# A change to a kernel

A Trainium2 kernel in raw Bass. Each change is traced through the code before it is run; then its result is given, and at the end why.

## The inputs

From the reference program:

~~~python
D_MODEL = 1024
BATCH = 1
SEQ = 256
DEPTH = 2
HEAD_DIM = 64
N_MIX_HEADS = D_MODEL // HEAD_DIM
A_Q_HEADS = N_MIX_HEADS // 2
A_KV_HEADS = 2
B_Q_HEADS = N_MIX_HEADS - A_Q_HEADS
B_KV_HEADS = 2
MIX_WIDTH = (A_Q_HEADS + B_Q_HEADS) * HEAD_DIM
QA_W = A_Q_HEADS * HEAD_DIM
KVA_W = A_KV_HEADS * HEAD_DIM
QB_W = B_Q_HEADS * HEAD_DIM
KVB_W = B_KV_HEADS * HEAD_DIM
IN_WIDTH = QA_W + 2 * KVA_W + QB_W + 2 * KVB_W
SPLITS = [QA_W, QA_W + KVA_W, QA_W + 2 * KVA_W, QA_W + 2 * KVA_W + QB_W,
          QA_W + 2 * KVA_W + QB_W + KVB_W]
BLOCK = 128
WINDOW = 128
GRID_W = 64
ROPE_THETA = 10000.0
ROPE_FREQS = HEAD_DIM // 4
PEER_HEADS = 8
PEER_NKEYS = 128
PEER_EXPERTS = PEER_NKEYS * PEER_NKEYS
PEER_DKEY = 256
PEER_TOPK = 16
PEER_CHUNK = 128
DEEPNORM_ALPHA = (2.0 * DEPTH) ** 0.25
DEEPNORM_BETA = (8.0 * DEPTH) ** -0.25
LN_EPS = 1e-5
RMS_EPS = 1e-6
NEG_INF = -1e30
DEPTH_2 = 1
MEM_LEN = 256
CONV_WIDTH = D_MODEL // 2
CONV_K = 3
ATT_HEADS = 8
KV_GROUPS = 2
def setup_inputs(seed=0):
    out = dict(first_inputs(seed))
    for name, value in second_inputs(seed + 1).items():
        if name != "x":
            out[name + "_2"] = value
    return out
def setup_inputs(seed=0):
    import zlib
    import numpy as np
    out = dict(_drawn_inputs(seed))
    spreads = {}
    factors = {'qn_g': 8.0,
     'kn_g': 7.188,
     'sink': 8.0,
     'gn_a_g': 3.714,
     'gn_b_g': 5.013,
     'pe_kc_2': 7.963}
    for name, (base, spread) in spreads.items():
        noise = np.random.default_rng([zlib.crc32(name.encode()), seed]).standard_normal(out[name].shape)
        drawn = base * np.exp(spread * noise) if base else spread * noise
        out[name] = __import__('jax').numpy.asarray(drawn.astype(out[name].dtype))
    for name, factor in factors.items():
        out[name] = (out[name] * factor).astype(out[name].dtype)
    return out
~~~

## The kernel

This version passes the check below. Parts that the changes do not touch are left out, as marked.

~~~python
import math
import numpy as np
import concourse.bass as bass
from concourse import mybir
from contextlib import ExitStack
P = 128
D = 1024
S = 256
DEPTH = 2
KB = D // P
TT = S // P
HD = 64
CW = 256
CHUNK = KB * CW
N_IN, N_O, N_WQ = 6, 4, 8
NK = 128
QW = CHUNK // 4
NPAIR = NK // 2
PH, TOPK = 8, 16
N_CONV, N_PROJ2 = 6, 6
P2W = 1304
NCMP = 15
# ... lines 23 to 28 left out
ARENA = NK * S
# ... lines 30 to 32 left out
def build(nc, A, out):
    F32, U32, I32, F32R = mybir.dt.float32, mybir.dt.uint32, mybir.dt.int32, mybir.dt.float32r
    ALU, ACT, AX = mybir.AluOpType, mybir.ActivationFunctionType, mybir.AxisListType
    MUL, ADD, SUB, MAX = ALU.mult, ALU.add, ALU.subtract, ALU.max
    ctx = ExitStack()
    with ctx:
        def sb(name, shape, dt=F32):
            return ctx.enter_context(nc.sbuf_tensor(name, shape, dt))
        def sem(name):
            return ctx.enter_context(nc.semaphore(name))
        arena = sb("arena", [P, ARENA])
# ... lines 44 to 54 left out
        ring = sb("ring", [P, 2, CHUNK])
        h = sb("h", [P, TT, D])
        wh = sb("wh", [P, 4, QW], F32R)
        wl = sb("wl", [P, 4, QW], F32R)
# ... lines 59 to 65 left out
        iota = sb("iota", [P, P])
        iota16 = sb("iota16", [P, TOPK])
# ... lines 68 to 77 left out
        qTc = region(28672, 2, S)
        scc = region(29184, 4, NK)
        scr = region(29696, 4, NK)
        s16 = region(30208, PH, 4 * TOPK)
        i16 = region(30720, PH, 4 * TOPK)
# ... lines 83 to 85 left out
        cand = peer_k[:, 0:2, :].rearrange("p t (i k) -> p t i k", i=1)[:, :, 0, :]
        candr = peer_k[:, 2:4, :].rearrange("p t (i k) -> p t i k", i=1)[:, :, 0, :]
        oneh = peer_k[:, 4:6, :].rearrange("p a b -> p (a b)").rearrange("p (a b) -> p a b", b=TOPK)
        t16 = sb("t16", [P, TT * TOPK])
        p16 = sb("p16", [P, TT * TOPK], U32)
        pj = sb("pj", [P, 2, TT * TOPK], U32)
        pf = sb("pf", [P, 2, TT * TOPK])
        sel = sb("sel", [P, 3, TT, PH * TOPK])
        selT = sb("selT", [P, 3, S])
# ... lines 95 to 101 stand in the diff
            return PS[:, 2 * s:2 * s + 2, :].rearrange("p a b -> p (a b)")
        acc = PS[:, 4:8, :].rearrange("p (t c) n -> p t (c n)", t=TT)
        chunk_in = [sem(f"chunk_in{s}") for s in (0, 1)]
        high_ready = [sem(f"high_ready{q}") for q in range(4)]
        parts_ready = [sem(f"parts_ready{q}") for q in range(4)]
        parts_free = [sem(f"parts_free{q}") for q in range(4)]
        xh_ready = [sem(f"xh_ready{s}") for s in (0, 1)]
        chunk_free = [sem(f"chunk_free{s}") for s in (0, 1)]
        act_full = [sem(f"act_full{s}") for s in (0, 1)]
        dve_full = [sem(f"dve_full{s}") for s in (0, 1)]
        slot_free = [sem(f"slot_free{s}") for s in (0, 1)]
# ... lines 113 to 124 left out
        sinkarg_ready, sinkexp_ready = sem("sinkarg_ready"), sem("sinkexp_ready")
        vals_ready = sem("vals_ready")
# ... lines 127 to 134 stand in the diff
        acc_ready = sem("acc_ready")
        h_ready = sem("h_ready")
# ... lines 137 to 148 left out
        dve_own, act_own, pool_own = sem("dve_own"), sem("act_own"), sem("pool_own")
# ... lines 150 to 199 left out
        qxT = region(4096, KB, S)
        kxT = region(6144, KB, S)
        vx = region(8192, TT, D)
# ... lines 203 to 206 left out
        def _(sp):
            def stream(src, n):
                with sp.Fori(0, n // 2) as i:
                    for s in (0, 1):
                        sp.wait_ge(chunk_free[s], 1)
                        sp.sem_inc(chunk_free[s], -1)
                        sp.dma_start(ring[:, s, :], src(2 * i + s)).then_inc(chunk_in[s], 16)
            def gain(at, *rows, block2=False):
                sp.wait_ge(gain_free[at], 1)
                sp.sem_inc(gain_free[at], -1)
                dst = (gains0, gains1, gains2)[at + block2 * at]
                for i, g in enumerate(rows):
                    sp.dma_start(dst[:, i, 0:g.shape[-1]],
                                 g.partition_broadcast(P)).then_inc(gain_in[2 * at + i], 16)
            for s in (0, 1):
                sp.sem_inc(chunk_free[s], 1)
            gain(0, A["ln_in_g"], A["ln_in_b"])
            with sp.Fori(0, DEPTH) as l:
# ... lines 225 to 227 left out
                sp.dma_start(ropeA[:, :, :, :], A["c_ropeA"]).then_inc(rope_in, 16)
                gain(1, A["gn_g"][l])
                sp.dma_start(biasB[:, :, :, :], A["c_biasB"]).then_inc(bias_in, 16)
                sp.wait_ge(keys_free, 1)
                sp.sem_inc(keys_free, -1)
                sp.dma_start(peer_k[:, :, :], A["peer_keys"][l]).then_inc(keys_in, 16)
# ... lines 234 to 241 left out
            gain(1, A["norm_mix_pre_2"], block2=True)
            stream(lambda c: A["w_in_2"][c], N_CONV + N_PROJ2)
            gain(0, A["norm_attn_out_2"])
            stream(lambda c: A["w1_2"][c], 8)
            gain(1, A["norm_mix_post_2"], block2=True)
            stream(lambda c: A["w_out_2"][c], 4)
            gain(0, A["norm_x_pre_2"])
            stream(lambda c: A["w_q_x_2"][c], 4)
            gain(1, A["norm_mem_2"], block2=True)
            stream(lambda c: A["w_kv_x_2"][c], 8)
            gain(0, A["norm_x_post_2"])
            stream(lambda c: A["w_o_x_2"][c], 4)
            gain(1, A["norm_ffn_pre_2"], block2=True)
            stream(lambda c: A["w_gate_up_2"][c], NFB)
            gain(0, A["norm_ffn_post_2"])
            stream(lambda c: A["w_down_2"][c], NFB // 2 - 1)
            sp.wait_ge(chunk_free[0], 1)
            sp.sem_inc(chunk_free[0], -1)
            sp.dma_start(ring[:, 0, :], A["w_down_2"][NFB // 2 - 1]).then_inc(chunk_in[0], 16)
# ... lines 261 to 265 left out
        def _(pool):
            def own(ins):
                ins.then_inc(pool_own, 1)
                pool.wait_ge(pool_own, 1)
                pool.sem_inc(pool_own, -1)
# ... lines 271 to 288 left out
            power(TT)
# ... lines 290 to 307 stand in the diff
                power(16)
                power(16)
                low_parts(N_O)
                power(TT)
                low_parts(N_WQ)
# ... lines 313 to 327 stand in the diff
            for i, (dst, src) in enumerate((
                    (causal[:, :, :], A["c_causal"]), (cmpbias[:, :, :], A["c_cmpbias"]),
                    (cmpmask[:, :, :], A["c_cmpmask"]), (hmask[:, :], A["c_hmask"]),
                    (peT[:, :, :], A["pe_2"]), (convw[:, :, :], A["conv_2"]),
                    (w2k[:, :, :, :], A["w2_2"]), (invf[:, :], A["c_invf"].partition_broadcast(P)))):
                pool.dma_start(dst, src).then_inc(consts_in[i], 16)
            pool.dma_start(pos_f[:, :].bitcast(I32), A["pos_2"]).then_inc(consts_in[8], 16)
# ... lines 335 to 341 left out
            pool.dma_start(memr[:, :, :], A["mem_2"][0].rearrange("(t p) d -> p t d", p=P)).then_inc(mem_in, 16)
# ... lines 343 to 352 left out
        def _(pe):
# ... lines 354 to 356 left out
            def transposes(s, full, pairs):
                pe.wait_ge(slot_free[s], 1)
                pe.sem_inc(slot_free[s], -1)
                for dst, src in pairs:
                    n = src.shape[0]
                    last = pe.transpose(dst, src, ident[0:n, 0:n])
                last.then_inc(full[s], 1)
            def to_xT(src):
# ... lines 365 to 370 left out
            def rows_by_chunk(s, full, width=CW):
                pe.wait_ge(slot_free[s], 1)
                pe.sem_inc(slot_free[s], -1)
                for q in range(4):
                    pe.wait_ge(parts_ready[q], 1)
                    pe.sem_inc(parts_ready[q], -1)
                    for t in range(TT):
                        for k in range(2):
                            for i, (x, w) in enumerate(((xh, wh), (xh, wl), (xl, wh))):
                                last = pe.matmul(PS[:, 2 * s + t, 0:width], x[:, 2 * q + k, t * P:(t + 1) * P],
# ... lines 381 to 404 left out
            def attention(units, score, sums=None, value=None):
# ... lines 406 to 420 left out
                for u in range(units):
# ... lines 422 to 433 left out
                    for r in range(4):
                        for o, v in value(u, s, r):
                            for st in range(TT):
                                last = pe.matmul(o, prT[:, u % 2, 2 * r + st, :], v(st), start=st == 0,
# ... lines 438 to 441 left out
            with pe.Fori(0, DEPTH):
                to_xT(h)
                loop2(N_IN, rows_by_chunk, dve_full)
                for ab in (1, 0):
                    pe.wait_ge(src_ready, 1)
                    pe.sem_inc(src_ready, -1)
                    for t in range(TT):
                        src = proj[:, t, 768:1408] if ab else qkr[:, t, :]
# ... lines 450 to 465 left out
                with pe.Fori(0, N_WQ // 2) as i:
                    for s in (0, 1):
# ... lines 468 to 471 left out
                        for t in range(TT):
                            for p in range(2):
                                last = pe.matmul(PS[:, 2, (2 * t + p) * NK:(2 * t + p + 1) * NK],
                                                 qTc[:, p, t * P:(t + 1) * P],
                                                 peer_k[:, 2 * i + s, p * NK:(p + 1) * NK], start=True, stop=True)
                        last.then_inc(dve_full[1], 1)
                pe.wait_ge(keys_in, 16)
                pe.sem_inc(keys_in, -16)
                def experts():
                    for j in range(2):
                        pe.wait_ge(slot_free[j], 1)
                        pe.sem_inc(slot_free[j], -1)
                        for q in (2 * j, 2 * j + 1):
                            pe.wait_ge(parts_ready[q], 1)
                            pe.sem_inc(parts_ready[q], -1)
                            for k in range(4):
                                at = 4 * (q % 2) + k
                                for i, (w, x) in enumerate(((wh, xh), (wh, xl), (wl, xh))):
                                    last = pe.matmul(PS[:, 2 * j, 0:S], w[:, q, k * P:(k + 1) * P], x[:, at, :],
                                                     start=at + i == 0, stop=at + i == 9)
                            if q % 2 == 0:
                                last.then_inc(parts_free[q], 1)
                        last.then_inc(act_full[j], 1)
# ... lines 495 to 498 left out
                for t in range(TT):
                    transposes(t, dve_full, [(ps2(t)[:, i * P:(i + 1) * P], sel[:, i, t, :]) for i in range(3)])
                with pe.Fori(0, S // 8):
# ... lines 502 to 515 stand in the diff
                                  start=True, stop=False)
                def weigh(end=False):
                    for j in range(2):
                        pe.wait_ge(wst_ready[j], 1)
                        pe.sem_inc(wst_ready[j], -1)
                        for c in range(2):
                            q = 2 * j + c
                            pe.wait_ge(parts_ready[q], 1)
                            pe.sem_inc(parts_ready[q], -1)
                            for t in range(TT):
                                for i, (x, w) in enumerate(((0, wh), (0, wl), (1, wh))):
                                    last = pe.matmul(acc[:, t, c * 512:(c + 1) * 512],
                                                     wst[x][:, j, t * P:(t + 1) * P], w[:, q, :],
                                                     start=False, stop=end and j == 1 and i == 2)
                            if c == 0:
                                last.then_inc(parts_free[q], 1)
                        last.then_inc(wst_used[j], 1)
# ... lines 533 to 546 left out
            for kv in range(2):
# ... lines 548 to 551 left out
                for c in range(4):
# ... lines 553 to 555 left out
                    for hb in range(2):
                        for j in range(8):
                            last = pe.matmul(PS[:, 2 * kv + hb, 0:2 * NCMP],
                                             ring[:, s, j * CW + hb * P:j * CW + (hb + 1) * P],
                                             kblk[:, kv, 8 * c + j, :], start=c + j == 0, stop=c + j == 10)
                    if c < 3:
                        last.then_inc(chunk_free[s], 1)
# ... lines 563 to 573 left out
            for g in range(2):
                for hb in range(2):
                    last = pe.matmul(PS[0:NCMP, 0, g * HD:(g + 1) * HD], hidT[:, 0, hb, g * NCMP:(g + 1) * NCMP],
# ... lines 577 to 580 left out
            for hb in range(2):
                last = pe.matmul(PS[0:120, 2, 0:HD], hidx[:, hb, :], w2k[:, 1, hb, :], start=hb == 0, stop=hb == 1)
# ... lines 583 to 645 left out
            for c in range(NFB // 2):
# ... lines 647 to 649 left out
                for b in range(2):
                    for t in range(TT):
                        for q in range(2):
                            last = pe.matmul(acc[:, t, q * 512:(q + 1) * 512], ffT[:, 2 * c + b, t * P:(t + 1) * P],
                                             ring[:, s, b * D + q * 512:b * D + (q + 1) * 512],
                                             start=c + b == 0, stop=c + b == NFB // 2, skip_group_check=True)
                if c == NFB // 2 - 1:
                    last.then_inc(acc_ready, 1)
                else:
                    last.then_inc(chunk_free[s], 1)
        @block.scalar
        def _(act):
            def high(s, q):
# ... lines 663 to 667 left out
                act.activation(wh[:, q, :], ring[:, s, q * QW:(q + 1) * QW], ACT.Copy).then_inc(high_ready[q], 1)
            def high_parts(n, between=None, result=None):
                for q in range(4):
                    high(0, q)
                if between:
                    between()
                def chunk(c, s):
                    for q in range(3):
                        high(s, q)
                    if result:
                        result(c - 1, 1 - s)
                    high(s, 3)
                with act.Fori(0, n // 2 - 1) as i:
                    chunk(2 * i + 1, 1)
                    chunk(2 * i + 2, 0)
# ... lines 683 to 693 stand in the diff
                    act.wait_ge(act_full[t], 1)
                    act.sem_inc(act_full[t], -1)
                    act.activation(xh[:, k0:k0 + nk, t * P:(t + 1) * P],
                                   ps2(t)[:, 0:nk * P].rearrange("p (k n) -> p k n", k=nk),
                                   ACT.Copy).then_inc(xh_ready[t], 1)
            def halves(s):
                return PS[:, 2 * s:2 * s + 2, 0:CW]
# ... lines 701 to 720 left out
            act.dma_start(h[:, :, :], A["x"][0].rearrange("(t p) d -> p t d", p=P)).then_inc(x_in, 16)
            act.dma_start(qkg[:, :, :], A["qk_g"].partition_broadcast(P)).then_inc(consts_in[20], 16)
            act.dma_start(sinks[:, :, :], A["sink"].partition_broadcast(P)).then_inc(consts_in[21], 16)
            for q in range(4):
                act.sem_inc(parts_free[q], 1)
            with act.Fori(0, DEPTH):
                high_parts(N_IN, to_xT)
                for ab in (1, 0):
                    for t in range(TT):
                        evac(t, qkT[:, ab, 0:5, t * P:(t + 1) * P],
# ... lines 731 to 741 stand in the diff
                    high(s, 0)
# ... lines 743 to 758 left out
                experts(NPAIR - 1, 1)
                expert(NPAIR - 1, 1, 0)
                expert(NPAIR - 1, 1, 1)
                act.drain().then_inc(gelu_done, 1)
# ... lines 763 to 768 stand in the diff
                act.wait_ge(ang_ready, 1)
# ... lines 770 to 779 left out
            for kv in range(2):
                act.wait_ge(act_full[kv], 1)
                act.sem_inc(act_full[kv], -1)
                act.sem_inc(chunk_free[1], 1)
# ... lines 784 to 788 left out
            act.wait_ge(act_full[0], 1)
            act.sem_inc(act_full[0], -1)
            act.activation(kcT[0:HD, 0:NCMP], PS[0:HD, 0, 0:NCMP], ACT.Copy)
            act.activation(kcT[HD:P, NCMP:2 * NCMP], PS[HD:P, 0, 0:NCMP], ACT.Copy).then_inc(slot_free[0], 1)
# ... lines 793 to 795 left out
            evac(0, prT_c[0:120, :, :], PS[0:120, 0, 0:2 * P].rearrange("p (t n) -> p t n", t=TT))
            act.wait_ge(var2_ready, 1)
            act.sem_inc(var2_ready, -1)
# ... lines 799 to 813 stand in the diff
            high_parts(NFB, to_xT, silu)
        @block.vector
        def _(dve):
            def own(ins):
                ins.then_inc(dve_own, 1)
                dve.wait_ge(dve_own, 1)
                dve.sem_inc(dve_own, -1)
            def bc(ap, *shape):
                return ap.to_broadcast([P, *shape])
            def power(n, scale, eps, sums):
                dve.tensor_scalar(ve[:, 0:n], sums, scale, eps, MUL, ADD).then_inc(var_ready, 1)
                dve.wait_ge(rstd_ready, 1)
                dve.sem_inc(rstd_ready, -1)
            def layer_norm(src, dst, at):
# ... lines 828 to 837 left out
                dve.wait_ge(gain_in[2 * at], 16)
                dve.sem_inc(gain_in[2 * at], -16)
                dve.wait_ge(gain_in[2 * at + 1], 16)
                dve.sem_inc(gain_in[2 * at + 1], -16)
# ... lines 842 to 846 left out
                dve.sem_inc(gain_free[at], 1)
            def rms_norm(src, dst, at, width=D):
# ... lines 849 to 853 left out
                dve.wait_ge(gain_in[2 * at], 16)
                dve.sem_inc(gain_in[2 * at], -16)
# ... lines 856 to 859 left out
                dve.sem_inc(gain_free[at], 1)
            def residual_rms(src, at):
                rms_norm(src, tmp1, at)
                own(dve.tensor_tensor(h[:, :, :], h[:, :, :], tmp1[:, :, :], ADD))
            def take_rows(s):
# ... lines 865 to 870 stand in the diff
                    dve.sem_inc(xh_ready[t], -1)
                    dve.tensor_tensor(xl[:, k0:k0 + nk, t * P:(t + 1) * P],
                                      ps2(t)[:, 0:nk * P].rearrange("p (k n) -> p k n", k=nk),
                                      xh[:, k0:k0 + nk, t * P:(t + 1) * P].bitcast(F32), SUB
# ... lines 875 to 905 left out
            def shift(u, s, biased=None, scale=1.0, sink=None):
# ... lines 907 to 919 left out
                dve.tensor_tensor(shf[:, b, :, :], shf[:, b, :, :], bc(mx[:, b, :].unsqueeze(2), 4, S),
                                  SUB).then_inc(shifted_ready, 1)
                if sink is not None:
                    dve.tensor_tensor(snk[:, b, :], sink, mx[:, b, :], SUB).then_inc(sinkarg_ready, 1)
# ... lines 924 to 936 left out
            with dve.Fori(0, DEPTH) as l:
                dve.sem_inc(src_ready, 1)
                dve.sem_inc(arena_free, 1)
# ... lines 940 to 945 stand in the diff
                                        ).then_inc(slot_free[s], 1)
                own(dve.engine_nop())
# ... lines 948 to 969 left out
                for ab in range(2):
                    at = 640 if ab == 0 else 1408
# ... lines 972 to 1010 left out
                own(dve.tensor_tensor(o_all[:, :, :], o_all[:, :, :], bc(gains1[:, 0, :].unsqueeze(1), TT, D), MUL))
                dve.sem_inc(gain_free[1], 1)
                dve.sem_inc(src_ready, 1)
# ... lines 1014 to 1019 stand in the diff
                                                 PS[:, 2 * s:2 * s + 2, 0:CW], MUL,
                                                 ADD).then_inc(slot_free[s], 1)
                own(dve.engine_nop())
                layer_norm(h, h, 1)
                dve.sem_inc(src_ready, 1)
# ... lines 1025 to 1030 stand in the diff
                        dve.sem_inc(slot_free[1], 1)
                        for a in range(4):
                            dve.max(s16c[:, a, 0:8], scc[:, a, :])
                        own(dve.engine_nop())
# ... lines 1035 to 1040 left out
                        own(dve.engine_nop())
                        for a in range(4):
                            dve.max_index(i16c[:, a, 8:16], s16c[:, a, 8:16], scr[:, a, :])
                        own(dve.engine_nop())
# ... lines 1045 to 1084 stand in the diff
                own(dve.tensor_reduce(gsm[:, :], g3, AX.X, ADD))
                own(dve.reciprocal(gsm[:, :], gsm[:, :]))
                own(dve.tensor_tensor(g3, g3, bc(gsm[:, :].unsqueeze(2), TT * PH, TOPK), MUL))
                dve.sem_inc(src_ready, 1)
                for t in range(TT):
                    dve.wait_ge(dve_full[t], 1)
                    dve.sem_inc(dve_full[t], -1)
                    dve.tensor_copy(selT[:, :, t * P:(t + 1) * P],
                                    ps2(t)[:, 0:3 * P].rearrange("p (i n) -> p i n", i=3)).then_inc(slot_free[t], 1)
                own(dve.engine_nop())
# ... lines 1095 to 1150 stand in the diff
                for j in range(2):
                    stage(0, j)
                    low(0, 2 * j)
                    low(0, 2 * j + 1)
# ... lines 1155 to 1157 left out
                weights(NPAIR - 1, 1)
                for j in range(2):
# ... lines 1160 to 1165 stand in the diff
            dve.sem_inc(arena_free, 1)
            dve.sem_inc(arena_free2, 1)
# ... lines 1168 to 1196 left out
                dve.tensor_scalar(rope2[:, 1, :, c], a3[:, 6, :, :], 1.0 if half else -1.0, None, MUL)
            own(dve.engine_nop())
            with dve.Fori(0, N_CONV // 2) as i:
                for s in (0, 1):
                    take_rows(s)
                    dve.tensor_copy(convT[:, bass.ds(4 * i + 2 * s, 2), :],
                                    PS[:, 2 * s:2 * s + 2, 0:S]).then_inc(slot_free[s], 1)
            with dve.Fori(0, (N_PROJ2 - 2) // 2) as i:
                for s in (0, 1):
                    take_rows(s)
# ... lines 1207 to 1212 stand in the diff
                                ).then_inc(slot_free[s], 1)
            own(dve.engine_nop())
# ... lines 1215 to 1302 left out
            for t, s in ((0, 1), (1, 0)):
# ... lines 1304 to 1308 left out
                dve.tensor_tensor(o_all[:, t, 0:512].rearrange("p (h d) -> p h d", d=HD),
                                  PS[:, 2 * s, :].rearrange("p (h d) -> p h d", d=HD),
                                  bc(dn_c[:, t, :].unsqueeze(2), 8, HD), MUL).then_inc(slot_free[s], 1)
# ... lines 1312 to 1339 left out
            low_xT(4, 4)
# ... lines 1341 to 1346 stand in the diff
                                        ).then_inc(slot_free[s], 1)
                own(dve.engine_nop())
# ... lines 1349 to 1352 left out
            dve.sem_inc(src_ready, 1)
# ... lines 1354 to 1361 stand in the diff
                                  ps2(s).rearrange("p (r d) -> p r d", r=4),
                                  bc(den[:, t, :].unsqueeze(2), 4, S), MUL).then_inc(slot_free[s], 1)
# ... lines 1364 to 1371 left out
            low_xT()
# ... lines 1373 to 1378 stand in the diff
                                      MUL).then_inc(slot_free[s], 1)
                    own(dve.engine_nop())
# ... lines 1381 to 1464 left out
~~~

## The check

Each version is built for the chip and then run in the instruction-level simulator with its race detector on. The run must end, and the outputs must be finite and agree with the reference within bounds. A version can fail by a data race, a semaphore race, a deadlock, NaN or inf, wrong values, a read of memory that it has not written, or a refusal by the build. The simulator fills memory that was never written with NaN and refuses most reads of bytes that still belong to an earlier tile. The race detector takes semaphore waits and drains, with what follows from them, as order. Queue order serves between TensorE's matmuls and transposes, except in the row-tile case below; on another engine it does not order a compute instruction's write after an earlier compute instruction's read, whatever the distance. It also counts as data races, when nothing orders them, two engines on one PSUM bank and 32-partition quadrant, reads included; two matmuls from different row tiles of one tiling mode into one bank and quadrant; and two Pool instructions in which different Q7 cores both read or both write the same 16 partitions, the cores being counted from each operand's start partition. A wait on an engine's compute instruction covers its earlier compute instructions. Most reads of SBUF or PSUM bytes last written under another tensor's name are refused, padding included.

## Change 1, to the kernel above

~~~diff
--- before.py
+++ after.py
@@ -95,7 +95,7 @@
         gsm = sb("gsm", [P, TT * PH])
         ohA = gains0[:, 0, :].rearrange("p (s n k) -> p s n k", s=2, n=4)
         ohB = gains0[:, 1, :].rearrange("p (s n k) -> p s n k", s=2, n=4)
-        key2 = sb("key2", [P, 2, 4])
+        gst = sb("gst", [P, 4 * NK])
         wst = [m[:, 0:2, :] for m in (xh, xl)]
         PS = ctx.enter_context(nc.psum_tensor("PS", [P, 8, 512], F32))
         def ps2(s):
@@ -127,8 +127,9 @@
         evac_done = sem("evac_done")
         oneh_ready = sem("oneh_ready")
         choices_ready = sem("choices_ready")
-        key2_ready = [sem(f"key2_ready{s}") for s in (0, 1)]
-        key2_used = [sem(f"key2_used{s}") for s in (0, 1)]
+        gates_ready, gates_used = sem("gates_ready"), sem("gates_used")
+        oneh_used = sem("oneh_used")
+        gates_done = sem("gates_done")
         routing_done = sem("routing_done")
         wst_ready = [sem(f"wst_ready{s}") for s in (0, 1)]
         wst_used = [sem(f"wst_used{s}") for s in (0, 1)]
@@ -290,18 +291,11 @@
             def low_parts(n):
                 with pool.Fori(0, n // 2):
                     for s in (0, 1):
-                        for q in range(4):
+                        for q in range(3):
                             pool.wait_ge(high_ready[q], 1)
                             pool.sem_inc(high_ready[q], -1)
-                            low = pool.tensor_tensor(wl[:, q, :], ring[:, s, q * QW:(q + 1) * QW],
-                                                     wh[:, q, :].bitcast(F32), SUB)
-                            if q < 3:
-                                low.then_inc(parts_ready[q], 1)
-                        low.then_inc(pool_own, 1)
-                        pool.wait_ge(pool_own, 1)
-                        pool.sem_inc(pool_own, -1)
-                        pool.sem_inc(parts_ready[3], 1)
-                        pool.sem_inc(chunk_free[s], 1)
+                            pool.tensor_tensor(wl[:, q, :], ring[:, s, q * QW:(q + 1) * QW],
+                                               wh[:, q, :].bitcast(F32), SUB).then_inc(parts_ready[q], 1)
             with pool.Fori(0, DEPTH):
                 low_parts(N_IN)
                 power(20)
@@ -313,15 +307,13 @@
                 low_parts(NPAIR)
                 pool.wait_ge(choices_ready, 1)
                 pool.sem_inc(choices_ready, -1)
+                av = arena[:, :].rearrange("p (e n) -> p n e", n=S)
                 with pool.Fori(0, S // 8) as i:
-                    for s in (0, 1):
-                        pool.wait_ge(key2_used[s], 1)
-                        pool.sem_inc(key2_used[s], -1)
-                        own(pool.tensor_copy(key2[:, s, :], selT[:, 1, bass.ds(8 * i + 4 * s, 4)]))
-                        for n in range(4):
-                            last = pool.tensor_scalar(ohB[:, s, n, :], iota[:, :], key2[:, s, n:n + 1], None,
-                                                      ALU.is_equal)
-                        last.then_inc(key2_ready[s], 1)
+                    pool.wait_ge(gates_ready, 1)
+                    pool.sem_inc(gates_ready, -1)
+                    a = av[:, bass.ds(8 * i, 4), :]
+                    pool.tensor_tensor(a, a, gst[:, :].rearrange("p (n e) -> p n e", n=4),
+                                       MUL).then_inc(gates_used, 1)
                 power(TT)
             pool.wait_ge(arena_free2, 1)
             pool.sem_inc(arena_free2, -1)
@@ -502,14 +494,12 @@
                     for s in (0, 1):
                         pe.wait_ge(oneh_ready, 1)
                         pe.sem_inc(oneh_ready, -1)
-                        pe.wait_ge(key2_ready[s], 1)
-                        pe.sem_inc(key2_ready[s], -1)
                         pe.wait_ge(slot_free[s], 1)
                         pe.sem_inc(slot_free[s], -1)
                         for n in range(4):
                             last = pe.matmul(PS[:, 2 * s, n * P:(n + 1) * P], ohA[:, s, n, :], ohB[:, s, n, :],
                                              start=True, stop=True)
-                        last.then_inc(dve_full[s], 1)
+                        last.then_inc((act_full[0], dve_full[1])[s], 1)
                 for t in range(TT):
                     for c in range(2):
                         pe.matmul(acc[:, t, c * 512:(c + 1) * 512], identa[:, :], h[:, t, c * 512:(c + 1) * 512],
@@ -683,11 +673,12 @@
                 chunk(n - 1, 1)
                 if result:
                     result(n - 1, 1)
-            def evac(s, dst, src, parts=False):
+            def evac(s, dst, src, parts=None):
                 act.wait_ge(act_full[s], 1)
                 act.sem_inc(act_full[s], -1)
-                if parts:
+                if parts is not None:
                     act.sem_inc(parts_free[3], 1)
+                    act.sem_inc(chunk_free[parts], 1)
                 act.activation(dst, src, ACT.Copy).then_inc(slot_free[s], 1)
             def to_xT(nk=KB, k0=0):
                 for t in range(TT):
@@ -731,11 +722,13 @@
                              ps2(t)[:, 0:640].rearrange("p (k n) -> p k n", k=5))
                 attention(8, lambda u: SQ if u < 4 else 1.0, lambda u: u >= 4)
                 high_parts(N_O, to_xT)
-                high_parts(N_WQ, to_xT, lambda c, s: evac(0, qTc[:, :, :], halves(0), True))
+                high_parts(N_WQ, to_xT, lambda c, s: evac(0, qTc[:, :, :], halves(0), s))
                 def expert(c, s, j):
                     act.wait_ge(act_full[j], 1)
                     act.sem_inc(act_full[j], -1)
                     act.sem_inc(parts_free[2 * j + 1], 1)
+                    if j == 1:
+                        act.sem_inc(chunk_free[s], 1)
                     act.activation(arena[:, bass.ts(2 * c + j, S)], PS[:, 2 * j, 0:S],
                                    ACT.Gelu).then_inc(slot_free[j], 1)
                 def experts(c, s):
@@ -763,6 +756,21 @@
                 act.wait_ge(smarg_ready, 1)
                 act.sem_inc(smarg_ready, -1)
                 act.activation(sel[:, 2, :, :], sel[:, 2, :, :], ACT.Exp).then_inc(smexp_ready, 1)
+                act.sem_inc(gates_used, 1)
+                with act.Fori(0, S // 8):
+                    act.wait_ge(act_full[0], 1)
+                    act.sem_inc(act_full[0], -1)
+                    act.sem_inc(oneh_used, 1)
+                    act.wait_ge(gates_used, 1)
+                    act.sem_inc(gates_used, -1)
+                    act.activation(gst[:, :], PS[:, 0, :], ACT.Copy).then_inc(act_own, 1)
+                    act.wait_ge(act_own, 1)
+                    act.sem_inc(act_own, -1)
+                    act.sem_inc(gates_ready, 1)
+                    act.sem_inc(slot_free[0], 1)
+                act.wait_ge(gates_used, 1)
+                act.sem_inc(gates_used, -1)
+                act.sem_inc(gates_done, 1)
                 high_parts(NPAIR)
             def to_xT_and_trig():
                 to_xT()
@@ -799,15 +807,16 @@
             act.activation(ss[:, :], ss[:, :], ACT.Sqrt).then_inc(std2_ready, 1)
             attention(8, lambda u: 1.0)
             high_parts(4, lambda: to_xT(nk=4, k0=4))
-            high_parts(4, to_xT, lambda c, s: evac(s, qxT[:, bass.ds(2 * c, 2), :], halves(s), True))
-            high_parts(4, to_xT, lambda c, s: evac(s, kxT[:, bass.ds(2 * c, 2), :], halves(s), True))
-            high_parts(4, None, lambda c, s: evac(s, vx[:, :, bass.ds(CW * c, CW)], halves(s), True))
+            high_parts(4, to_xT, lambda c, s: evac(s, qxT[:, bass.ds(2 * c, 2), :], halves(s), s))
+            high_parts(4, to_xT, lambda c, s: evac(s, kxT[:, bass.ds(2 * c, 2), :], halves(s), s))
+            high_parts(4, None, lambda c, s: evac(s, vx[:, :, bass.ds(CW * c, CW)], halves(s), s))
             attention(TT, lambda u: 1.0 / 16)
             high_parts(4, to_xT)
             def silu(c, s):
                 act.wait_ge(act_full[s], 1)
                 act.sem_inc(act_full[s], -1)
                 act.sem_inc(parts_free[3], 1)
+                act.sem_inc(chunk_free[s], 1)
                 act.wait_ge(act_used, 1)
                 act.sem_inc(act_used, -1)
                 act.activation(sil[:, s, :], PS[:, 2 * s, 0:S], ACT.Silu).then_inc(silu_done, 1)
@@ -865,6 +874,16 @@
                 dve.wait_ge(dve_full[s], 1)
                 dve.sem_inc(dve_full[s], -1)
                 dve.sem_inc(parts_free[3], 1)
+                dve.sem_inc(chunk_free[s], 1)
+            def low(s, q):
+                dve.wait_ge(high_ready[q], 1)
+                dve.sem_inc(high_ready[q], -1)
+                dve.tensor_tensor(wl[:, q, :], ring[:, s, q * QW:(q + 1) * QW],
+                                  wh[:, q, :].bitcast(F32), SUB).then_inc(parts_ready[q], 1)
+            def low_parts(n):
+                with dve.Fori(0, n // 2):
+                    for s in (0, 1):
+                        low(s, 3)
             def low_xT(nk=KB, k0=0):
                 for t in range(TT):
                     dve.wait_ge(xh_ready[t], 1)
@@ -940,6 +959,7 @@
                 low_xT()
                 with dve.Fori(0, N_IN // 2) as i:
                     for s in (0, 1):
+                        low(s, 3)
                         take_rows(s)
                         dve.tensor_copy(proj[:, :, bass.ds(512 * i + 256 * s, 256)],
                                         PS[:, 2 * s:2 * s + 2, 0:CW]
@@ -1014,6 +1034,7 @@
                 low_xT()
                 with dve.Fori(0, N_O // 2) as i:
                     for s in (0, 1):
+                        low(s, 3)
                         take_rows(s)
                         c = bass.ds(512 * i + 256 * s, 256)
                         dve.scalar_tensor_tensor(h[:, :, c], h[:, :, c], ALPHA,
@@ -1025,6 +1046,7 @@
                 low_xT()
                 with dve.Fori(0, N_WQ // 2) as i:
                     for s in (0, 1):
+                        low(s, 3)
                         dve.wait_ge(dve_full[1], 1)
                         dve.sem_inc(dve_full[1], -1)
                         own(dve.tensor_copy(scc[:, :, :], PS[:, 2, :].rearrange("p (a n) -> p a n", a=4)))
@@ -1045,40 +1067,46 @@
                         c = 2 * i + s
                         dve.tensor_copy(s16[:, c, :], s16c[:, :, :].rearrange("p a k -> p (a k)"))
                         own(dve.tensor_copy(i16[:, c, :], i16c[:, :, :].rearrange("p a k -> p (a k)")))
-                with dve.Fori(0, PH) as c:
-                    sv = s16[:, c, :].rearrange("p (t a k) -> p t a k", t=TT, a=2)
-                    iv = i16[:, c, :].rearrange("p (t a k) -> p t a k", t=TT, a=2)
-                    for t in range(TT):
-                        dve.tensor_tensor(cand[:, t, :].rearrange("p (i j) -> p i j", i=TOPK),
-                                          bc(sv[:, t, 0, :].unsqueeze(2), TOPK, TOPK),
-                                          bc(sv[:, t, 1, :].unsqueeze(1), TOPK, TOPK), ADD)
-                    own(dve.engine_nop())
-                    for t in range(TT):
-                        k = TOPK * t
-                        own(dve.max(t16[:, k:k + 8], cand[:, t, :]))
-                        dve.max_index(p16[:, k:k + 8], t16[:, k:k + 8], cand[:, t, :])
-                        own(dve.match_replace(candr[:, t, :], t16[:, k:k + 8], cand[:, t, :], -3e38))
-                        own(dve.max(t16[:, k + 8:k + 16], candr[:, t, :]))
-                        own(dve.max_index(p16[:, k + 8:k + 16], t16[:, k + 8:k + 16], candr[:, t, :]))
-                    dve.tensor_scalar(pj[:, 0, :], p16[:, :], 4, None, ALU.logical_shift_right)
-                    own(dve.tensor_scalar(pj[:, 1, :], p16[:, :], 15, None, ALU.bitwise_and))
-                    own(dve.tensor_copy(pf[:, :, :], pj[:, :, :]))
-                    for a in range(2):
-                        own(dve.tensor_tensor(oneh[:, :, :], bc(iota16[:, :].unsqueeze(1), TT * TOPK, TOPK),
-                                              bc(pf[:, a, :].unsqueeze(2), TT * TOPK, TOPK), ALU.is_equal))
+                with dve.Fori(0, PH // 2) as cc:
+                    for u in (0, 3):
+                        c = 2 * cc + u // 3
+                        sv = s16[:, c, :].rearrange("p (t a k) -> p t a k", t=TT, a=2)
+                        iv = i16[:, c, :].rearrange("p (t a k) -> p t a k", t=TT, a=2)
                         for t in range(TT):
-                            x = oneh[:, TOPK * t:TOPK * t + TOPK, :]
-                            dve.tensor_tensor(x, x, bc(iv[:, t, a, :].unsqueeze(1), TOPK, TOPK), MUL)
+                            dve.tensor_tensor(cand[:, t, :].rearrange("p (i j) -> p i j", i=TOPK),
+                                              bc(sv[:, t, 0, :].unsqueeze(2), TOPK, TOPK),
+                                              bc(sv[:, t, 1, :].unsqueeze(1), TOPK, TOPK), ADD)
                         own(dve.engine_nop())
-                        own(dve.tensor_reduce(sel[:, a, :, bass.ts(c, TOPK)],
-                                              oneh[:, :, :].rearrange("p (t k) j -> p t k j", t=TT), AX.X, ADD))
-                    for t in range(TT):
-                        dve.tensor_scalar(sel[:, 2, t, bass.ts(c, TOPK)], t16[:, TOPK * t:TOPK * t + TOPK],
-                                          t16[:, TOPK * t:TOPK * t + 1], None, SUB)
-                    own(dve.engine_nop())
+                        low(u % 2, 3)
+                        for t in range(TT):
+                            k = TOPK * t
+                            own(dve.max(t16[:, k:k + 8], cand[:, t, :]))
+                            dve.max_index(p16[:, k:k + 8], t16[:, k:k + 8], cand[:, t, :])
+                            own(dve.match_replace(candr[:, t, :], t16[:, k:k + 8], cand[:, t, :], -3e38))
+                            own(dve.max(t16[:, k + 8:k + 16], candr[:, t, :]))
+                            own(dve.max_index(p16[:, k + 8:k + 16], t16[:, k + 8:k + 16], candr[:, t, :]))
+                        low((u + 1) % 2, 3)
+                        dve.tensor_scalar(pj[:, 0, :], p16[:, :], 4, None, ALU.logical_shift_right)
+                        own(dve.tensor_scalar(pj[:, 1, :], p16[:, :], 15, None, ALU.bitwise_and))
+                        own(dve.tensor_copy(pf[:, :, :], pj[:, :, :]))
+                        for a in range(2):
+                            own(dve.tensor_tensor(oneh[:, :, :], bc(iota16[:, :].unsqueeze(1), TT * TOPK, TOPK),
+                                                  bc(pf[:, a, :].unsqueeze(2), TT * TOPK, TOPK), ALU.is_equal))
+                            for t in range(TT):
+                                x = oneh[:, TOPK * t:TOPK * t + TOPK, :]
+                                dve.tensor_tensor(x, x, bc(iv[:, t, a, :].unsqueeze(1), TOPK, TOPK), MUL)
+                            own(dve.engine_nop())
+                            own(dve.tensor_reduce(sel[:, a, :, bass.ts(c, TOPK)],
+                                                  oneh[:, :, :].rearrange("p (t k) j -> p t k j", t=TT), AX.X, ADD))
+                        low((u + 2) % 2, 3)
+                        for t in range(TT):
+                            dve.tensor_scalar(sel[:, 2, t, bass.ts(c, TOPK)], t16[:, TOPK * t:TOPK * t + TOPK],
+                                              t16[:, TOPK * t:TOPK * t + 1], None, SUB)
+                        own(dve.engine_nop())
                 dve.sem_inc(keys_free, 1)
                 dve.sem_inc(routing_done, 1)
                 dve.sem_inc(smarg_ready, 1)
+                low_parts(NPAIR - 3 * PH)
                 dve.wait_ge(smexp_ready, 1)
                 dve.sem_inc(smexp_ready, -1)
                 g3 = sel[:, 2, :, :].rearrange("p t (h k) -> p (t h) k", h=PH)
@@ -1095,56 +1123,46 @@
                 dve.wait_ge(gelu_done, 1)
                 dve.sem_inc(gelu_done, -1)
                 dve.sem_inc(choices_ready, 1)
-                for s in (0, 1):
-                    dve.sem_inc(key2_used[s], 1)
                 av = arena[:, :].rearrange("p (e n) -> p n e", n=S)
                 def onehots(i, s):
                     for n in range(4):
                         at = 8 * i + 4 * s + n
-                        last = dve.tensor_scalar(ohA[:, s, n, :], iota[:, :], selT[:, 0, bass.ds(at, 1)],
-                                                 selT[:, 2, bass.ds(at, 1)], ALU.is_equal, MUL)
+                        dve.tensor_scalar(ohA[:, s, n, :], iota[:, :], selT[:, 0, bass.ds(at, 1)],
+                                          selT[:, 2, bass.ds(at, 1)], ALU.is_equal, MUL)
+                        last = dve.tensor_scalar(ohB[:, s, n, :], iota[:, :], selT[:, 1, bass.ds(at, 1)], None,
+                                                 ALU.is_equal)
                     last.then_inc(oneh_ready, 1)
-                def gate_in(i, s):
-                    dve.wait_ge(dve_full[s], 1)
-                    dve.sem_inc(dve_full[s], -1)
-                    dve.sem_inc(key2_used[s], 1)
-                    a = av[:, bass.ds(8 * i + 4 * s, 4), :]
-                    dve.tensor_tensor(a, a, PS[:, 2 * s, :].rearrange("p (n e) -> p n e", n=4),
-                                      MUL).then_inc(slot_free[s], 1)
+                def gate_in(i):
+                    dve.wait_ge(dve_full[1], 1)
+                    dve.sem_inc(dve_full[1], -1)
+                    a = av[:, bass.ds(8 * i + 4, 4), :]
+                    dve.tensor_tensor(a, a, PS[:, 2, :].rearrange("p (n e) -> p n e", n=4),
+                                      MUL).then_inc(slot_free[1], 1)
                 onehots(0, 0)
+                onehots(0, 1)
                 with dve.Fori(0, S // 8 - 1) as i:
-                    onehots(i, 1)
-                    gate_in(i, 0)
+                    dve.wait_ge(oneh_used, 1)
+                    dve.sem_inc(oneh_used, -1)
                     onehots(i + 1, 0)
-                    gate_in(i, 1)
-                onehots(S // 8 - 1, 1)
-                gate_in(S // 8 - 1, 0)
-                gate_in(S // 8 - 1, 1)
-                own(dve.engine_nop())
-                for s in (0, 1):
-                    dve.wait_ge(key2_used[s], 1)
-                    dve.sem_inc(key2_used[s], -1)
+                    gate_in(i)
+                    onehots(i + 1, 1)
+                gate_in(S // 8 - 1)
+                dve.wait_ge(oneh_used, 1)
+                dve.sem_inc(oneh_used, -1)
+                dve.wait_ge(gates_done, 1)
+                dve.sem_inc(gates_done, -1)
                 def stage(c, j):
                     w = arena[:, bass.ts(2 * c + j, S)]
                     own(dve.tensor_copy(wst[0][:, j, :], w))
                     dve.tensor_tensor(wst[1][:, j, :], w, wst[0][:, j, :].bitcast(F32),
                                       SUB).then_inc(wst_ready[j], 1)
-                def low(s, q):
-                    dve.wait_ge(high_ready[q], 1)
-                    dve.sem_inc(high_ready[q], -1)
-                    part = dve.tensor_tensor(wl[:, q, :], ring[:, s, q * QW:(q + 1) * QW],
-                                             wh[:, q, :].bitcast(F32), SUB)
-                    if q < 3:
-                        part.then_inc(parts_ready[q], 1)
-                    else:
-                        own(part)
-                        dve.sem_inc(parts_ready[3], 1)
-                        dve.sem_inc(chunk_free[s], 1)
                 def weights(c, s):
                     for j in range(2):
                         dve.wait_ge(wst_used[j], 1)
                         dve.sem_inc(wst_used[j], -1)
                         dve.sem_inc(parts_free[2 * j + 1], 1)
+                        if j == 1:
+                            dve.sem_inc(chunk_free[1 - s], 1)
                         stage(c, j)
                         low(s, 2 * j)
                         low(s, 2 * j + 1)
@@ -1160,6 +1178,7 @@
                     dve.wait_ge(wst_used[j], 1)
                     dve.sem_inc(wst_used[j], -1)
                     dve.sem_inc(parts_free[2 * j + 1], 1)
+                dve.sem_inc(chunk_free[1], 1)
                 dve.wait_ge(acc_ready, 1)
                 dve.sem_inc(acc_ready, -1)
                 layer_norm(acc, h, 0)
@@ -1207,6 +1226,7 @@
                     dve.tensor_copy(proj2[:, :, bass.ds(512 * i + 256 * s, 256)],
                                     PS[:, 2 * s:2 * s + 2, 0:CW]).then_inc(slot_free[s], 1)
             for s, w in ((0, CW), (1, 24)):
+                low(s, 3)
                 take_rows(s)
                 dve.tensor_copy(proj2[:, :, 1024 + 256 * s:1024 + 256 * s + w],
                                 PS[:, 2 * s:2 * s + 2, 0:w]
@@ -1341,6 +1361,7 @@
             def rows_to(dst):
                 with dve.Fori(0, 2) as i:
                     for s in (0, 1):
+                        low(s, 3)
                         take_rows(s)
                         dve.tensor_copy(dst[:, :, bass.ds(512 * i + 256 * s, 256)],
                                         PS[:, 2 * s:2 * s + 2, 0:CW]
@@ -1354,8 +1375,10 @@
             low_xT()
             dve.wait_ge(mem_in, 16)
             rms_norm(memr, o_all, 1)
+            low_parts(4)
             dve.sem_inc(src_ready, 1)
             low_xT()
+            low_parts(8)
             def finish3(t, s):
                 own(dve.reciprocal(den[:, t, :], PS[:, 4 + t, 0:4]))
                 dve.tensor_tensor(o_all[:, t, :].rearrange("p (r d) -> p r d", r=4),
@@ -1373,6 +1396,7 @@
             dve.sem_inc(act_used, 2)
             with dve.Fori(0, NFB // 2) as i:
                 for s in (0, 1):
+                    low(s, 3)
                     dve.wait_ge(silu_done, 1)
                     dve.sem_inc(silu_done, -1)
                     dve.tensor_tensor(ffT[:, 2 * i + s, :], sil[:, s, :], PS[:, 2 * s + 1, 0:S],
~~~

### Trace

1. Hunks in the diff's order.
 - `key2` becomes `gst [P, 512]`.
 - `key2_ready/used` give way to `gates_ready`, `gates_used`, `oneh_used`, `gates_done`.
 - Pool `low_parts` keeps q 0..2 and loses q 3 and its `chunk_free` increment.
 - Pool's one-hot loop becomes a multiply of arena by `gst`.
 - PE signals `act_full[0]` for s=0 and `dve_full[1]` for s=1.
 - ACT `evac`, `expert` and `silu` increment `chunk_free`.
 - ACT gains a gates loop between the `Exp` and `high_parts(NPAIR)`.
 - DVE gains `low_parts`, its `low` moves up and is simplified, and `take_rows` increments `chunk_free[s]`.
 - Calls `low(s, 3)` are put into the N_IN, N_O, N_WQ, routing, last-two-projection, `rows_to` and NFB loops.
 - `onehots`, `gate_in` and the text after them are rewritten, and `weights` returns ring slots.

2. New operands. `gst` is 2 KiB per partition against 32 bytes for `key2`, so growth is small. ACT writes it from `PS[:, 0, :]`. Pool reads SBUF only (`arena`, `gst`), so no Pool instruction touches PSUM. Arena view `av[:, 8i:8i+4, :]` is [P, 4, 128], matching `gst` viewed as n=4, e=128. This is legal, and `gst` is written before its first read through `gates_ready`.

3. N_IN: can `chunk_free[s]` rise while the ring is still being read? Pool's reads of q 0..2 increment `parts_ready[0..2]`, and DVE's read of q 3 increments `parts_ready[3]`. PE waits on all four before the matmul that raises `dve_full[s]`, which `take_rows` waits on. ACT's ring reads come before `high_ready`. All readers are ordered before the increment, so it closes there.

4. Can `low` overwrite `wl[:, 3]` while PE reads the previous chunk? ACT raises `high_ready[3]` after its wait on a part's freedom (the lines inside `high` are left out). `parts_free[3]` is raised only after the previous chunk's `dve_full` or `act_full`. This agrees with `parts_free` having one initial credit.

5. Routing loop counts. `Fori(0, 4)` with u = 0, 3 gives slots u%2, (u+1)%2, (u+2)%2. Trip 0 gives 0,1,0 then 1,0,1, and every trip repeats this. That is 24 chunks in alternating slots. `low_parts(64 - 24)` does 40 more starting at slot 0, total 64 = NPAIR. In N_WQ the `low(s, 3)` precedes the wait for scores, so PE can finish the chunk. `expert(c, s, 1)` returns slot s after `act_full[1]`, which needs q 2 and 3 of that chunk. Balanced.

6. Gates loop, s=0. ACT puts one credit in `gates_used`. Trip 0: `act_full[0]`, `oneh_used` to 1, credit taken, `gst` written, own wait, `gates_ready` and `slot_free[0]`. Pool multiplies tokens 0..3 and raises `gates_used`. Trip 1 waits on that before rewriting `gst`. After trip 31 one more wait consumes Pool's 32nd increment, then `gates_done`. Credits 1 + 32 match 32 + 1 waits.

7. One-hots. `onehots(0, 0)` and `onehots(0, 1)` fill both slots. In trip i, slot 0 is refilled after `oneh_used`, which follows PE's matmuls on slot 0. Slot 1 is refilled after `gate_in(i)`, which waited for `dve_full[1]`. DVE takes 31 + 1 of the 32 `oneh_used`. Every reuse has a wait that covers the PE reads.

8. Do Pool and DVE meet in arena? Pool has tokens 8i..8i+3, DVE 8i+4..8i+7. These are distinct bytes. Both come after ACT's Gelu writes: DVE through `gelu_done`, Pool through `choices_ready`. No overlap.

9. The removed block after the last gate. Before the change the text was `gate_in(S // 8 - 1, 1)` followed by `own(dve.engine_nop())`, whose wait made DVE's own arena writes complete before `stage`. After the change it reads `gate_in(S // 8 - 1)`, then waits on `oneh_used` and `gates_done`, then (after definitions only) `stage(0, 0)`.

 The last `gate_in(31)` writes `av[:, 252:256, :]`, that is columns 252..255 of each expert block of 256. `stage(0, 0)` does `own(dve.tensor_copy(wst[0][:, 0, :], w))` with `w = arena[:, 0:256]`, reading columns 252..255 just written. Does any wait cover that write?
 - `oneh_used` trip 31 comes from ACT after `act_full[0]`, raised by PE's s=0 matmuls of trip 31. PE earlier waited for `slot_free[1]` from `gate_in(29)` at the latest.
 - `gates_done` comes from ACT after Pool's last multiply. Pool waited on `gates_ready` from ACT. Neither waits on `gate_in(31)`.
 - `gate_in(31)` increments only `slot_free[1]`, which none of these chains waits for.

 So the write by `gate_in(31)` and the read by `stage(0, 0)` have only DVE queue order, with only sequencer waits between them. The Trainium skill's VectorE page says that the drain between DVE ops does not make a same-engine read-after-write safe without a semaphore, and measures stale tail columns. The printed code after `gate_in` includes no `own` and no DVE engine instruction before the copy. The pair is unordered on every schedule, in the first layer.

10. Do the two waits help by accident of time? ACT's `gates_done` may come before or after DVE's multiply of trip 31, since both start from separate PE matmuls. Timing gives no ordering.

11. Remaining: `weights`. At j=1 it returns `chunk_free[1 - s]` after `wst_used[1]`, the slot of chunk c−1. The final `chunk_free[1]` returns chunk 63. Correct.

12. Second block. The loops `Fori(0, N_CONV // 2)` and `Fori(0, (N_PROJ2 - 2) // 2)` call `take_rows` with no `low(s, 3)`; only the last two of 12 chunks get one. Pool's `low_parts` no longer produces q 3. The Pool and PE lines of this phase are left out. If they use `low_parts` and wait for all four parts, PE would wait for `parts_ready[3]` of the first chunk while DVE waits in `take_rows`: a likely hang. It lies after both layers, so after step 9.

13. Weighing. Step 9 is certain from printed lines and is met in the first layer. Step 12 would come later and rests partly on unseen lines. The forecast is that the version fails, first by a data race on arena between `gate_in(31)` and `stage(0, 0)`, with a hang as the second candidate.

Verdict before the run: it fails with a data race (chance of passing: 3 in 100).

### Result

The version failed with a data race.

~~~text
RaceCondition: Single-core race (core 0)
READ(arena) without proper synchronization with prior op WRITE(arena) which is DVE instruction #1213, but this READ is only synchronized with DVE instructions through #1212.
Prior Instruction I-6119 : DVE TensorTensor out=[dt.float32@arena_set+252:[[32768, 128], [1, 4], [256, 128]]] in=[dt.float32@arena_set+252:[[32768, 128], [1, 4], [256, 128]], dt.float32@PS_set+1024:[[4096, 128], [1, 512]]] op=AluOpType.mult  update:S[slot_free1]++1
Current Instruction I-6124 : DVE TensorCopy out=[dt.float32r@xh_set:[[2048, 128], [1, 256]]] in=[dt.float32@arena_set:[[32768, 128], [1, 256]]]  update:S[dve_own]++1
~~~

## Trying a fix

Step 9 found it: WRITE #1213 (I-6119, tokens 252..255, bumping `slot_free1`) is `gate_in(31)`; the READ (I-6124, synchronized through #1212) is the copy in `stage(0, 0)`. A completion wait belongs after the last gate. Step 12's missing `low(s, 3)` calls are likely needed too.

~~~diff
--- before.py
+++ after.py
@@ -1148,4 +1148,5 @@
                     onehots(i + 1, 1)
                 gate_in(S // 8 - 1)
+                own(dve.engine_nop())
                 dve.wait_ge(oneh_used, 1)
                 dve.sem_inc(oneh_used, -1)
@@ -1218,4 +1219,5 @@
             with dve.Fori(0, N_CONV // 2) as i:
                 for s in (0, 1):
+                    low(s, 3)
                     take_rows(s)
                     dve.tensor_copy(convT[:, bass.ds(4 * i + 2 * s, 2), :],
@@ -1223,4 +1225,5 @@
             with dve.Fori(0, (N_PROJ2 - 2) // 2) as i:
                 for s in (0, 1):
+                    low(s, 3)
                     take_rows(s)
                     dve.tensor_copy(proj2[:, :, bass.ds(512 * i + 256 * s, 256)],
~~~

The waited `engine_nop` completes every gate multiply before `stage(0, 0)` reads arena. The two loops then supply quarter 3 for the first 6 + 4 of 12 chunks, so each `take_rows` finds its matmuls fed. If left-out lines already supply that quarter, the extra waits on `high_ready[3]` would hang. The order of Pool's `power` and `low_parts` around `rms_norm(memr, o_all, 1)` is unseen and could also hang. A pass is somewhat more likely than not. Chance of passing: 66 in 100.

The patched version deadlocked.

~~~text
DeadlockException: Deadlock detected!
simulate(): machine quiescent with 5 timeline(s) still parked — deadlock:
  Core 0: ACT waits for PE, PE waits for DVE, DVE waits for SP, SP waits for ACT.
  The program has branches, so an instruction said to be still to come may never run.
  Core 0: ACT is stuck at I-4590 (EventSemaphore, just before kernel.py:682): act_full0 (Sem118) is 0 and must be >= 1. PE I-2875 (Matmult, kernel.py:387) would add 1, but comes 12 instructions after I-2863, where PE is stuck; 8 more instructions would add to it.
  Core 0: PE is stuck at I-2863 (EventSemaphore, just before kernel.py:387): parts_ready3 (Sem109) is 0 and must be >= 1. DVE I-7061 (TensorTensor, kernel.py:881) would add 1, but comes 9 instructions after I-7047, where DVE is stuck; 7 more instructions would add to it.
[cut]
~~~

### A second try, on top of the first

The race on arena is gone; a deadlock it hid now shows, and the message is cut. PE I-2863 lacks `parts_ready3`. DVE I-7061, line 881, is in `low`; it and 7 more match the eight calls from `low_parts(4)` on, so DVE stands in `rms_norm(memr, o_all, 1)`. Waiting for SP there is `gain_in[2]`. SP issues `gain(1, A["norm_mem_2"], block2=True)` only after four `w_q_x_2` chunks, but the third needs `chunk_free[0]` from ACT's `evac`, held at `act_full0` by PE. The change set this off by placing `low_parts(4)` behind that norm. The gain must come before the stream. Moving `low_parts(4)` ahead of the norm instead is likely to cross Pool's `power`, which DVE appears to have passed.

~~~diff
--- before.py
+++ after.py
@@ -248,6 +248,6 @@
             stream(lambda c: A["w_out_2"][c], 4)
             gain(0, A["norm_x_pre_2"])
+            gain(1, A["norm_mem_2"], block2=True)
             stream(lambda c: A["w_q_x_2"][c], 4)
-            gain(1, A["norm_mem_2"], block2=True)
             stream(lambda c: A["w_kv_x_2"][c], 8)
             gain(0, A["norm_x_post_2"])
~~~

The gain needs only `gain_free[1]`, returned by the norm that uses `norm_mix_post_2`, which needs no `w_q_x_2` chunk. DVE can then finish the memory norm and reach `low_parts(4)`, and the cycle opens. Buffer reuse stays behind the same semaphore. The remaining risks are Pool's unseen order of `power` and `low_parts`, and a later fault in the parts not yet simulated, such as `low_parts(8)` or the `NFB` loop. Chance of passing: 77 in 100.

The patched version passed the check.

The check confirms that the cycle opens, and no later fault shows; it was not run on a chip. The patch cures the fault and keeps the change. It adds an order: SP now holds the `w_q_x_2` loads until `gain_free[1]` returns. The second try's "must" is too strong: by the same reasoning a gain issued before the third chunk would also open the cycle. The waited `engine_nop` of the first try completes DVE's gate multiplies only; Pool's are covered by `gates_done`. Placing DVE in `rms_norm(memr, o_all, 1)` and Pool's order were partly inferred from left-out lines. The two added `low(s, 3)` calls were not tested alone.

## Why change 1 failed

A wait on an engine's compute instruction covers its earlier compute instructions, and queue order alone does not make a DVE read after a DVE write safe; the Trainium skill's VectorE page says the same of the drain between DVE ops. Before the change, `own(dve.engine_nop())` after the last gate gave that wait.

The second fault has its own rule: a load placed in SP's queue behind a stream of ring chunks is issued only when enough of those chunks have been returned. An engine that must help to return them cannot first wait for that load. Before the change Pool made all low parts of this stream and returned its slots, so DVE could wait for the gain while the chunks went on.

On a chip the unsynchronized read is a real hazard: that page measured stale tail columns read by the very next op. With sequencer waits between, whether this pair reads stale data is not run.

The trace in hindsight. The forecast was right, and step 9 decided it.

Step 12 suspected a missing `low(s, 3)` in the `N_CONV` and projection loops; it rested partly on left-out Pool and PE lines. The patched version has both calls and passes, which fits the suspicion, but the hang that step 12 expected was not run. Step 4 also leaned on left-out lines inside `high`, and its "only" is wrong: `weights` raises `parts_free[3]` after `wst_used[1]`. That too follows the previous chunk's matmuls, so its conclusion stands.

The trace did not test the order of `norm_mem_2` and `low_parts(4)` around the `w_q_x_2` stream. The first try's run deadlocked there, a second fault that the race had hidden.

To carry over. When a rewrite of a DVE loop drops the completion wait after its last write, check that a drain, or a wait that traces back to that write or to a later DVE compute instruction, comes before DVE reads the bytes; waits on other engines' semaphores may not cover it. When work on a stream moves to another engine, check also that this engine does not first wait for a load queued behind that stream.
